# A change to a kernel

A Trainium2 kernel in Tile for eight cores. Each change is traced through the code before it is run; then its result is given, and at the end why.

## The inputs

From the reference program:

~~~python
D_MODEL = 1024
BATCH = 1
SEQ = 1024
DEPTH = 2
CHUNK = 64
N_META = 16
N_A_LAYERS = DEPTH // 2
N_B_LAYERS = DEPTH - N_A_LAYERS
GDN_HEADS = 8
GDN_HEAD_DIM = 128
GDN_WIDTH = GDN_HEADS * GDN_HEAD_DIM
CONV_WIDTH = 4
SB_HEADS = 16
SB_HEAD_DIM = 64
SB_WIDTH = SB_HEADS * SB_HEAD_DIM
SB_BLOCK = 128
D_FF = -(-(8 * D_MODEL) // (3 * 256)) * 256
GDN_IN_COLS = 4 * GDN_WIDTH + 2 * GDN_HEADS
EPS = 1e-6
kernel_name = "yoco_gdn_stickbreaking_hybrid"
_drawn_inputs = setup_float32
def setup_float32(seed: int = 0) -> dict:
    key = jax.random.key(0)
    ks = jax.random.split(key, 20)
    f32 = jnp.float32
    dense = lambda k, shape, fan_in: jax.random.normal(k, shape, f32) * (fan_in ** -0.5)
    gain = lambda k, shape: 1.0 + 0.02 * jax.random.normal(k, shape, f32)
    dt = jnp.exp(jax.random.uniform(ks[5], (N_A_LAYERS, GDN_HEADS), f32, math.log(1e-3), math.log(1e-1)))
    return {
        "x": jax.random.normal(ks[0], (BATCH, SEQ, D_MODEL), f32),
        "meta_tokens": jax.random.normal(ks[1], (N_META, D_MODEL), f32),
        "gdn_norm_g": gain(ks[2], (N_A_LAYERS, D_MODEL)),
        "gdn_w_in": dense(ks[3], (N_A_LAYERS, D_MODEL, GDN_IN_COLS), D_MODEL),
        "gdn_conv_w": dense(ks[4], (N_A_LAYERS, CONV_WIDTH, 3 * GDN_WIDTH), CONV_WIDTH),
        "gdn_a_log": jnp.log(jax.random.uniform(ks[6], (N_A_LAYERS, GDN_HEADS), f32, 1.0, 16.0)),
        "gdn_dt_bias": dt + jnp.log(-jnp.expm1(-dt)),
        "gdn_onorm_g": gain(ks[7], (N_A_LAYERS, GDN_HEAD_DIM)),
        "gdn_w_out": dense(ks[8], (N_A_LAYERS, GDN_WIDTH, D_MODEL), GDN_WIDTH),
        "kv_norm_g": gain(ks[9], (D_MODEL,)),
        "w_kv": dense(ks[10], (D_MODEL, 2 * SB_WIDTH), D_MODEL),
        "sb_norm_g": gain(ks[11], (N_B_LAYERS, D_MODEL)),
        "sb_w_q": dense(ks[12], (N_B_LAYERS, D_MODEL, SB_WIDTH), D_MODEL),
        "sb_w_o": dense(ks[13], (N_B_LAYERS, SB_WIDTH, D_MODEL), SB_WIDTH),
        "ffn_norm_g": gain(ks[14], (DEPTH, D_MODEL)),
        "ffn_w_gate_up": dense(ks[15], (DEPTH, D_MODEL, 2 * D_FF), D_MODEL),
        "ffn_w_down": dense(ks[16], (DEPTH, D_FF, D_MODEL), D_FF),
        "final_norm_g": gain(ks[17], (D_MODEL,)),
    }
def setup_float32(seed=0):
    import zlib
    import numpy as np
    out = dict(_drawn_inputs(seed))
    spreads = {}
    factors = {'gdn_onorm_g': 4.438,
     'kv_norm_g': 5.395,
     'sb_norm_g': 8.0,
     'ffn_norm_g': 3.021,
     'final_norm_g': 2.872}
    for name, (base, spread) in spreads.items():
        noise = np.random.default_rng([zlib.crc32(name.encode()), seed]).standard_normal(out[name].shape)
        drawn = base * np.exp(spread * noise) if base else spread * noise
        out[name] = __import__('jax').numpy.asarray(drawn.astype(out[name].dtype))
    for name, factor in factors.items():
        out[name] = (out[name] * factor).astype(out[name].dtype)
    return out
def setup_inputs():
    return {k: jnp.asarray(v).astype(jnp.bfloat16) for k, v in setup_float32(0).items()}
~~~

## The kernel

This version passes the check below. Parts that the changes do not touch are left out, as marked.

~~~python
from contextlib import ExitStack
import numpy as np
import concourse.bass as bass
import concourse.tile as tile
from concourse import mybir
from concourse.kernels.custom_comms.mesh import (
    tile_mesh_allgather_device,
    tile_mesh_alltoall_device,
)
FP = mybir.dt.float32
BF = mybir.dt.bfloat16
HF = mybir.dt.float16
AF = mybir.ActivationFunctionType
OP = mybir.AluOpType
D = 1024
L = 1152
NC_ = 9
EPS = 1e-6
DFF = 2816
GROUPS = [list(range(8))]
ASC = 1.0 / 16.0
NSLOT = 9
WARM = (6, 7, 6)
NSLOT2 = 7
DBG = 0
LNEXP = "natural_log_exp_and_others"
MANUAL = {mybir.EngineType.Activation}
def input_shard_spec():
    ax = ("core_a", "core_b", "hbm")
    return {"gdn_a_log": (None, ax), "gdn_dt_bias": (None, ax)}
def _consts():
    j = np.arange(128)[:, None]
    i = np.arange(128)[None, :]
    eye = (i == j).astype(np.float32)
    ones = np.ones((128, 128), np.float32)
    parts = [eye, ones, -(j >= i).astype(np.float32), -ones]
    parts.append(np.where(j < i, 0.0, -30000.0))
    parts.append((j < i).astype(np.float32))
    parts.append(np.where(j <= i, 0.0, -60000.0))
    for l in range(7):
        b = 1 << l
        cols = np.array([n for n in range(128) if n % (2 * b) < b])[None, :]
        m = (j // (2 * b) == cols // (2 * b)) & (j % (2 * b) >= b)
        parts.append(-m.astype(np.float32))
    parts.append(np.zeros((128, 64), np.float32))
    c16 = np.concatenate(parts, axis=1).astype(np.float16)
    c32 = np.concatenate([(j <= i).astype(np.float32), ones, eye], axis=1).astype(np.float32)
    return c16, c32
def kernel(tc, ins, outs):
    nc = tc.nc
    V, S, P, PE, SP = nc.vector, nc.scalar, nc.gpsimd, nc.tensor, nc.sync
    out = outs[0]
    c16_np, c32_np = _consts()
    c16_d = nc.inline_tensor(c16_np, name="kc16")
    c32_d = nc.inline_tensor(c32_np, name="kc32")
    pid_s = SP.partition_id()
    pid_p = P.partition_id()
    with tc.sbuf_pool(name="per", bufs=1) as per, tc.sbuf_pool(name="ring", bufs=1) as ringp, ExitStack() as top:
        c16 = per.tile([128, 11, 128], HF, name="c16")
        c32 = per.tile([128, 3, 128], FP, name="c32")
        ident = c16[:, 0, :]
        ones = c16[:, 1, :]
        ntri = c16[:, 2, :]
        nones = c16[:, 3, :]
        bigm = c16[:, 4, :]
        strict = c16[:, 5, :]
        bigi = c16[:, 6, :]
        pmask = [c16[:, 7 + l // 2, (l % 2) * 64 : (l % 2) * 64 + 64] for l in range(7)]
        triu32 = c32[:, 0, :]
        ones32 = c32[:, 1, :]
        ident32 = c32[:, 2, :]
        epst = per.tile([128, 1], FP, name="epst")
        V.memset(epst[:], EPS)
        mhalf = per.tile([128, 6], FP, name="mhalf")
        V.memset(mhalf[:], -0.5)
        hA = per.tile([128, 8, 130], FP, name="hA")
        hB = per.tile([128, 8, 130], FP, name="hB")
        snd1 = per.tile([128, 8, 130], HF, name="snd1")
        rcv1 = per.tile([128, 8, 130], HF, name="rcv1")
        def dump(ap):
            with tc.sbuf_pool(name="dbg", bufs=1) as dp:
                t = dp.tile([128, 1024], BF, name="dbgt")
                V.tensor_copy(t[:].rearrange("p (a b) -> p a b", b=128) if len(ap.shape) == 3 else t[:], ap)
                SP.dma_start(out=out[0, 0:128, :], in_=t[:])
        def keep_warm(ps, dep, n):
            for _ in range(n):
                PE.matmul(ps[:, 0:512].rearrange("p (a b) -> p a b", b=128), dep, c16[:, 0:4, :], start=True, stop=True)
        def slot(pool, tag, nbuf, src_list, cols, nk, gate):
            t = pool.tile([128, 4096], BF, name=tag, tag=tag, bufs=nbuf)
            v = t[:, 0 : nk * cols].rearrange("p (k c) -> p k c", c=cols)
            if gate is not None:
                P.tensor_copy(v[0:1, 0, 0:1], gate)
            for dst, src in src_list:
                SP.dma_start(out=v[:, dst[0] : dst[1], dst[2] : dst[3]], in_=src)
            return v
        ring1 = (ringp, "wsl", NSLOT)
        def load_rows(ring, w, b0, nb, gate=None):
            slots = []
            for b in range(b0, b0 + nb, 4):
                n = min(4, b0 + nb - b)
                srcs = [((0, n, 0, 1024), w[b * 128 : (b + n) * 128, :].rearrange("(k p) c -> p k c", p=128))]
                slots.append(slot(*ring, srcs, 1024, 4, gate))
            return slots
        def load_cols(ring, w, c0, ncols, gate=None, step=512):
            r = []
            for c in range(c0, c0 + ncols, step):
                r.append(slot(*ring, [((0, 8, 0, step), w[:, c : c + step].rearrange("(k p) c -> p k c", p=128))], step, 8, gate))
            return r
        def load_gu(ring, w, j0, j1, gate=None):
            r = []
            for j in range(j0, j1):
                srcs = [
                    ((0, 8, 0, 256), w[:, j * 256 : (j + 1) * 256].rearrange("(k p) c -> p k c", p=128)),
                    ((0, 8, 256, 512), w[:, DFF + j * 256 : DFF + (j + 1) * 256].rearrange("(k p) c -> p k c", p=128)),
                ]
                r.append(slot(*ring, srcs, 512, 8, gate))
            return r
        with tc.sbuf_pool(name="gdn", bufs=1, side="right") as g, tc.psum_pool(name="gps", bufs=1) as pp, ExitStack() as st:
            g1 = st.enter_context(tc.sbuf_pool(name="gdn1", bufs=1))
            mo = st.enter_context(ExitStack())
            mo.enter_context(tc.manual_schedule(engines=MANUAL))
            def psf(tag, nb):
                return pp.tile([128, 512], FP, name=tag, tag=tag, bufs=nb)
            def pj_():
                return psf("pj", 2)
            def iv_():
                return psf("iv", 4)
            def psh(dt=HF, tag="pj", nb=2):
                return pp.tile([128, 1024], dt, name=tag + "h", tag=tag, bufs=nb)
            wi = ins["gdn_w_in"]
            def wcols(c0, n, pid):
                return wi[0, :, bass.ds(pid * n + c0, n)].rearrange("(k p) c -> p k c", p=128)
            w_raw = g1.tile([128, 4, 8, 128], BF, name="w_raw")
            w_ab = g1.tile([128, 8, 2], BF, name="w_ab")
            xs = [g1.tile([128, 2, 1024], BF, name="xs%d" % i) for i in range(5)]
            vst = g1.tile([8, 128], BF, name="vst")
            vstc = g1.tile([12, 128], BF, name="vstc")
            vst2 = g1.tile([64, 128], BF, name="vst2")
            sc = g.tile([128, 2], BF, name="sc")
            onb = g1.tile([128, 128], BF, name="onb")
            xo = xs[4][:, 1, :]
            xm = g1.tile([16, 128], BF, name="xm")
            def xload(t):
                SP.dma_start(out=xs[t // 2][:, t % 2, :], in_=ins["x"][0, (t - 1) * 128 : t * 128, :])
            def wload(part):
                SP.dma_start(out=w_raw[:, part], in_=wcols(part * 1024, 128, pid_s))
            V.memset(xs[0][:, 0, :], 0.0)
            S.dma_start(out=c16[:, 0:2, :], in_=c16_d[:, 0:256].rearrange("p (a b) -> p a b", b=128))
            S.dma_start(out=vst[:], in_=ins["gdn_norm_g"][0, :].rearrange("(k p) -> k p", p=128))
            xload(1)
            SP.dma_start(out=xs[0][112:128, 0, :], in_=ins["meta_tokens"][:, :])
            xload(2)
            for u in range(2):
                SP.dma_start(out=w_ab[:, :, u : u + 1], in_=wcols(4096 + 8 * u, 1, pid_s))
            P.dma_start(
                out=vstc[:],
                in_=ins["gdn_conv_w"][0].rearrange("i (a c) -> (i a) c", c=1024)[:, bass.ds(pid_p * 128, 128)],
            )
            P.dma_start(out=sc[:, 0:1], in_=ins["gdn_a_log"][0:1, 0:1].partition_broadcast(128))
            P.dma_start(out=sc[:, 1:2], in_=ins["gdn_dt_bias"][0:1, 0:1].partition_broadcast(128))
            wload(1)
            SP.dma_start(out=c32[:], in_=c32_d[:, :].rearrange("p (a b) -> p a b", b=128))
            wload(0)
            xload(3)
            SP.dma_start(out=c16[:, 2:11, :], in_=c16_d[:, 256:1408].rearrange("p (a b) -> p a b", b=128))
            wload(2)
            for t in range(4, 9):
                xload(t)
            wload(3)
            SP.dma_start(out=onb[:], in_=ins["gdn_onorm_g"][0:1, :].partition_broadcast(128))
            for n, (nm, row) in enumerate(
                [("ffn_norm_g", 0), ("ffn_norm_g", 1), ("kv_norm_g", None), ("sb_norm_g", 0), ("final_norm_g", None)]
            ):
                src = ins[nm][:] if row is None else ins[nm][row, :]
                SP.dma_start(out=vst2[n * 8 : (n + 1) * 8, :], in_=src.rearrange("(k p) -> k p", p=128))
            SP.dma_start(out=xo, in_=ins["x"][0, bass.ds(pid_s * 128, 128), :])
            SP.dma_start(out=xm[:], in_=ins["meta_tokens"][bass.ds(pid_s * 2, 2), :].rearrange("t (k p) -> (t k) p", p=128))
            ident_b = g1.tile([128, 128], BF, name="ident_b")
            V.tensor_copy(ident_b[:], ident)
            S.preload_act_table_set(LNEXP)
            xT = g1.tile([128, 8, L], HF, name="xT")
            ssq = g.tile([128, NC_], FP, name="ssq")
            rs = g.tile([128, NC_], FP, name="rs")
            rsh = g.tile([128, NC_], FP, name="rsh")
            rb = [g1.tile([128, 384], FP, name="rb%d" % i) for i in range(3)]
            ab = g.tile([128, NC_, 2], FP, name="ab")
            diag = g1.tile([128, 12, 128], HF, name="diag")
            gv = g1.tile([128, 8], FP, name="gv")
            gvc = g1.tile([128, 12], FP, name="gvc")
            scf = g.tile([128, 2], FP, name="scf")
            nexpa = g.tile([128, 1], FP, name="nexpa")
            beta = g.tile([128, NC_], FP, name="beta")
            betah = g.tile([128, NC_], FP, name="betah")
            gg = g.tile([128, NC_], FP, name="gg")
            GG = g.tile([128, 2, NC_], FP, name="GG")
            nG = g.tile([128, NC_], FP, name="nG")
            eGL = g.tile([128, 2, NC_], FP, name="eGL")
            eG, egl = eGL[:, 0, :], eGL[:, 1, :]
            eglG = g.tile([128, NC_], FP, name="eglG")
            eG16 = g.tile([128, NC_], HF, name="eG16")
            mst = st.enter_context(ExitStack())
            mst.enter_context(tc.manual_schedule(engines={mybir.EngineType.PE, mybir.EngineType.Pool}))
            def xtile(t, after=None):
                xt = xs[t // 2][:, t % 2, :]
                lo = 0 if t else 96
                ps = psh(BF, "iv", 4)
                pst = ps[:].rearrange("p (k c) -> p k c", c=128)
                for k in range(8):
                    PE.transpose(pst[:, k, lo:128], xt[lo:128, k * 128 : (k + 1) * 128], ident_b[lo:128, lo:128])
# ... lines 210 to 214 left out
                junk = g1.tile([128, 1024], BF, name="junk", tag="junk", bufs=1)
                S.activation(junk[:], xt, AF.Square, accum_out=ssq[:, t : t + 1])
            def stats_a(gi):
                cs = slice(3 * gi, 3 * gi + 3)
                if gi == 0:
                    S.activation(rs[:, cs], ssq[:, cs], AF.Ln, bias=epst[:], scale=1.0 / D)
                    S.activation(rs[:, cs], rs[:, cs], AF.Exp, scale=-0.5)
                else:
                    P.tensor_scalar(rs[:, cs], ssq[:, cs], 1.0 / D, EPS, op0=OP.mult, op1=OP.add)
                    P.tensor_tensor(rs[:, cs], rs[:, cs], mhalf[:, 0:3], op=OP.pow)
                P.tensor_scalar(rsh[:, cs], rs[:, cs], 0.5, None, op0=OP.mult)
                pa = iv_()
                for q in range(3):
                    t = 3 * gi + q
                    for k in range(8):
                        PE.matmul(pa[:, 2 * q : 2 * q + 2], xT[:, k, t * 128 : (t + 1) * 128], w_ab[:, k, :], start=k == 0, stop=k == 7)
                V.tensor_tensor(
                    ab[:, cs, :], pa[:, 0:6].rearrange("p (q u) -> p q u", u=2), rs[:, cs].unsqueeze(2).to_broadcast([128, 3, 2]), op=OP.mult
                )
            def stats_b(gi):
                pr = iv_()
                for q in range(3):
                    c = 3 * gi + q
                    PE.matmul(pr[:, q * 128 : (q + 1) * 128], rs[:, c : c + 1].to_broadcast([128, 128]), ident32, start=True, stop=True)
                V.tensor_copy(rb[gi][:], pr[:, 0:384])
            def gates(c0, n):
                cs = slice(c0, c0 + n)
                sp_ = g.tile([128, 2, n], FP, name="spt%d" % c0)
                sa_ = g.tile([128, 2, n], FP, name="spa%d" % c0)
# ... lines 244 to 267 left out
            PB = [g.tile([128, 7, 3, 128], HF, name="PB%d" % i) for i in range(2)]
            pj = [g1.tile([128, L], HF, name="pj%d" % i) for i in range(3)]
# ... lines 270 to 274 left out
            def gv_T():
                pv = iv_()[:].bitcast(BF)
                PE.transpose(pv[:, 0:8], vst[:], ident_b[0:8, 0:8])
                V.tensor_copy(gv[:], pv[:, 0:8])
# ... lines 279 to 290 left out
            for n in (1, 4, 7, 10, 0, 3, 6, 9, 2, 5, 8, 11):
                V.tensor_scalar(diag[:, n, :], ident, gvc[:, n : n + 1], None, op0=OP.mult)
            next(g0)
            mst.close()
# ... lines 295 to 297 left out
            vec = per.tile([128, 48], FP, name="vec")
            def gains_T():
                pv = psh(BF)
                PE.transpose(pv[:, 0:40], vst2[0:40, :], ident_b[0:40, 0:40])
                S.copy(vec[:, 8:48], pv[:, 0:40])
                yield
            def gt(nm, gi, shape, dt=HF):
                return g.tile(shape, dt, name="%s_%d" % (nm, gi))
            def half(t, b, h):
                return t.rearrange("p c (n h b) -> p c n h b", h=2, b=b)[:, :, :, h, :]
            S32 = g.tile([128, 128], FP, name="S32")
            onh = g1.tile([128, 128], HF, name="onh")
            P.tensor_scalar(onh[:], onb[:], 0.5, None, op0=OP.mult)
            idb = ident.unsqueeze(1).to_broadcast([128, 3, 128])
            ST = {}
            TS = [dict() for _ in range(3)]
            def decay(gi):
                c0 = 3 * gi
                psE = iv_()
                PE.matmul(psE[:, 0:384].rearrange("p (c i) -> p c i", i=128), ident, bigi.unsqueeze(1).to_broadcast([128, 3, 128]), start=True, stop=False)
                E = gt("E", gi, [128, 3, 128])
                for q in range(3):
# ... lines 320 to 322 left out
                X = gt("X", gi, [128, 3, 128])
                Y = gt("Y", gi, [128, 3, 128])
# ... lines 325 to 327 left out
            def proj(gi):
                s0 = 112 if gi == 0 else 384 * gi
                s1 = 384 * (gi + 1)
                n = s1 - s0
# ... lines 332 to 337 left out
                def conv(part):
                    pc = pj_()
                    for i in range(4):
                        PE.matmul(pc[:, 0:n], diag[:, i * 3 + part, :], pj[part][:, s0 - 3 + i : s1 - 3 + i], start=i == 0, stop=i == 3)
                    th = g1.tile([128, 384], HF, name="th", tag="th", bufs=2)
                    S.activation(th[:, lo:384], pc[:, 0:n], AF.Tanh, scale=0.5)
                    V.scalar_tensor_tensor(qkv[part][:, lo:384], th[:, lo:384], 1.0, pc[:, 0:n], op0=OP.add, op1=OP.mult)
                    if part < 2:
                        sq = g1.tile([128, 384], BF, name="sq", tag="sq", bufs=2)
                        P.tensor_tensor(sq[:], qkv[part][:], qkv[part][:], op=OP.mult)
                        TS[gi]["sq%d" % part] = sq
# ... lines 349 to 361 left out
            def gate(gi):
                sg = gt("sg", gi, [128, 3, 128])
                TS[gi]["sg"] = sg
                for q in range(3):
# ... lines 366 to 369 left out
                    th = g1.tile([128, 384], HF, name="th", tag="th", bufs=2)
# ... lines 371 to 374 left out
            def inv(gi):
                T = TS[gi]
                c0 = 3 * gi
                qhT, khT, vT = T["qkv"]
                E, X, Y = T["E"], T["X"], T["Y"]
# ... lines 380 to 398 left out
                for q in range(3):
                    PE.matmul(pb[:, q * 128 : (q + 1) * 128], b16[:, q : q + 1].to_broadcast([128, 128]), ident, start=True, stop=True)
                kbT = g.tile([128, 384], HF, name="kbT", tag="kU%d" % gi, bufs=1)
                V.tensor_tensor(kbT[:], khT[:], pb[:, 0:384], op=OP.mult)
# ... lines 403 to 412 left out
                AT = gt("AT", gi, [128, 3, 128])
                V.tensor_tensor(AT[:], pA[:, 0:384].rearrange("p (c i) -> p c i", i=128), E[:], op=OP.mult)
                yield
                def extra(l):
                    if l == 0:
                        pk = psh(HF, "iv", 4)
                        pk3 = pk[:].rearrange("p (c i) -> p c i", i=128)
                        for q in range(3):
                            o = slice(q * 128, (q + 1) * 128)
                            PE.transpose(pk3[:, q, :], khT[:, o], ident)
                            PE.transpose(pk3[:, 4 + q, :], vT[:, o], ident)
                        T["pk3"] = pk3
                        kvt = xs[gi][:].bitcast(HF).rearrange("p a d -> p (a d)")[:, 0:768].rearrange("p (a c i) -> p a c i", a=2, c=3)
# ... lines 426 to 433 left out
                    if l == 2:
# ... lines 435 to 442 left out
                        for q in range(3):
                            PE.matmul(psG[:, q * 128 : (q + 1) * 128], eG16[:, c0 + q : c0 + q + 1].to_broadcast([128, 128]), ident, start=True, stop=True)
                        eGb = gt("eGb", gi, [128, 384])
                        S.copy(eGb[:], psG[:, 0:384])
# ... lines 447 to 449 left out
                for l in range(7):
# ... lines 451 to 465 left out
                    if l < 6:
                        pX = iv_()
                        px3 = pX[:, 0:192].rearrange("p (c n b) -> p c n b", c=3, b=b)
                        PE.matmul(px3, ident, half(X[:], b, 0), start=True, stop=False)
                        for q in range(3):
                            PE.matmul(px3[:, q], Y[:, q, :], half(Pl, b, 0)[:, q], start=False, stop=q == 2)
                    PE.matmul(py3, ident, half(Y[:], b, 1), start=True, stop=False)
                    for q in range(3):
                        PE.matmul(py3[:, q], Pl[:, q, :], half(Y[:], b, 1)[:, q], start=False, stop=q == 2)
# ... lines 475 to 482 left out
                nwT = gt("nwT", gi, [128, 3, 128])
                S.mul(nwT[:], pw[:, 0:384].rearrange("p (c i) -> p c i", i=128), -1.0)
                T["nwT"] = nwT
                pw = iv_()
                for q in range(3):
                    PE.matmul(pw[:, q * 128 : (q + 1) * 128], Y[:, q, :], T["Vb"][:, q, :], start=True, stop=True)
                Ub = g.tile([128, 3, 128], HF, name="Ub", tag="kU%d" % gi, bufs=1)
# ... lines 490 to 495 left out
            def finish(c, og, so):
                on = g.tile([128, 128], HF, name="on", tag="on", bufs=3)
                S.mul(on[:], og, so[:])
                pt = psh()
                PE.transpose(pt[:, 0:128], on[:], ident)
                if c == 0:
                    S.copy(snd1[:, :, 128:130], pt[:, 112:128].rearrange("p (r t) -> p r t", t=2))
                else:
                    S.copy(snd1[:, c - 1, 0:128], pt[:, 0:128])
                return on
            def scan(gi):
                T = TS[gi]
                for q in range(3):
# ... lines 509 to 514 left out
                    if c > 0:
                        PE.matmul(pu, T["nwT"][:, q, :], S16[:], start=True, stop=True)
                        U_ = g.tile([128, 128], HF, name="U", tag="U", bufs=2)
                        V.tensor_tensor(U_[:], pu, T["Ub"][:, q, :], op=OP.add)
                        U = U_[:]
                        PE.matmul(po, T["qdT"][:, q * 128 : (q + 1) * 128], S16[:], start=True, stop=False)
                    else:
                        U = T["Ub"][:, 0, :]
# ... lines 523 to 525 left out
                    if c < NC_ - 1:
                        PE.matmul(pS, T["Kd"][:, q, :], U, start=True, stop=True)
                        Sn = g.tile([128, 128], HF, name="S16", tag="S16", bufs=3)
                        if c == 0:
                            V.tensor_copy(Sn[:], pS)
                            V.tensor_copy(S32[:], pS)
                        else:
                            V.scalar_tensor_tensor(Sn[:], S32[:], egl[:, c : c + 1], pS, op0=OP.mult, op1=OP.add)
                            V.scalar_tensor_tensor(S32[:], S32[:], egl[:, c : c + 1], pS, op0=OP.mult, op1=OP.add)
                        ST["S16"] = Sn
                    PE.matmul(po, T["attnT"][:, q, :], U, start=c == 0, stop=True)
                    junk2 = g.tile([128, 128], BF, name="junk2", tag="junk2", bufs=2)
                    so = g.tile([128, 1], FP, name="so", tag="so", bufs=4)
# ... lines 539 to 546 left out
            def residual():
                ps = psh(BF)
                pst = ps[:].rearrange("p (k c) -> p k c", c=128)
                for k in range(8):
                    PE.transpose(pst[:, k, :], xo[:, k * 128 : (k + 1) * 128], ident_b[:])
                S.copy(hA[:, :, 0:128], pst)
                yield
                ps = psh(BF)
                PE.transpose(ps[:, 0:16], xm[:], ident_b[0:16, 0:16])
                S.copy(hA[:, :, 128:130], ps[:, 0:16].rearrange("p (t k) -> p k t", k=8))
                yield
            done = set()
            def seq(*items):
                for key, x in items:
                    yield from x
                    done.add(key)
            def drive(live, until=None):
                while live and until not in done:
                    for st_ in list(live):
                        need, gen = st_[0:2]
                        for _ in range(2 if len(st_) > 2 and "p2" not in done else 1):
                            if st_ in live and need <= done and next(gen, StopIteration) is StopIteration:
                                live.remove(st_)
            def decays(i, wait):
                for _ in range(wait):
                    yield
                decay(i)
                yield
            def prep(gi):
                for q in range(3):
                    xtile(3 * gi + q)
                    yield
                stats_a(gi)
                yield
                stats_b(gi)
                yield
            def delay(n):
                for _ in range(n):
                    yield
            def until(key):
                while key not in done:
                    yield
# ... lines 589 to 606 left out
            drive(streams, "i2")
            with tc.manual_schedule(engines={mybir.EngineType.PE}):
                drive(streams)
            for f in fins:
# ... lines 611 to 617 left out
        if DBG == 3:
            dump(snd1[:, :, 0:128])
            return
        tile_mesh_alltoall_device(tc, rcv1[:], snd1[:], replica_groups=GROUPS)
        dn1 = load_rows(ring2, ins["ffn_w_down"][0], 0, 12, rcv1[0:1, 0, 0:1])
        dn1 += load_rows(ring1, ins["ffn_w_down"][0], 12, 10)
# ... lines 624 to 626 left out
        MG = [(0, 3), (3, 6), (6, 8)]
        def gains(pool, h, n, specs):
            ts = [pool.tile([128, 8, 130], HF, name=nm) for nm, _ in specs]
            def cb(a, b):
                for t, (_, gi) in zip(ts, specs):
                    for m in range(a, b):
                        f = vec[:, gi * 8 + m : gi * 8 + m + 1]
                        if m % 2:
                            S.mul(t[:, m, 0:n], h[:, m, 0:n], f)
                        else:
                            V.tensor_scalar(t[:, m, 0:n], h[:, m, 0:n], f, None, op0=OP.mult)
            return ts, cb
        def out_proj(pool, pp, ws, rhs, n, hin, hout, scale, nk, cb, nm):
            sq = pool.tile([128, 8, 130], BF, name="sqh" + nm)
            for a, b in MG:
                ps = pp.tile([128, 512], FP, name="ps", tag="ps", bufs=7)
                for m in range(a, b):
                    o = ps[:, (m - a) * n : (m - a + 1) * n]
                    for k in range(nk):
                        PE.matmul(o, ws[k // 4][:, k % 4, m * 128 : (m + 1) * 128], rhs[:, k, 0:n], start=k == 0, stop=k == nk - 1)
                src = ps[:, 0 : (b - a) * n].rearrange("p (m t) -> p m t", t=n)
                V.scalar_tensor_tensor(hout[:, a:b, 0:n], src, scale, hin[:, a:b, 0:n], op0=OP.mult, op1=OP.add)
                if cb is not None:
                    cb(a, b)
                S.activation(sq[:, a:b, 0:n], hout[:, a:b, 0:n], AF.Square)
                if a == 0:
                    S.preload_act_table_set(LNEXP)
            return sq
        def rstd_of(pool, pp, sq, n, nm):
            ps = pp.tile([128, 512], FP, name="psr", tag="psr", bufs=1)
            for m in range(8):
                PE.matmul(ps[:, 0:n], ones, sq[:, m, 0:n], start=m == 0, stop=m == 7)
            r = pool.tile([128, 130], FP, name="rstd" + nm)
            S.activation(r[:, 0:n], ps[:, 0:n], AF.Ln, bias=epst[:], scale=1.0 / D)
            S.activation(r[:, 0:n], r[:, 0:n], AF.Exp, scale=-0.5)
            return r
        def ffn(pool, pp, hn, sq, h, hout, n, gu, dn, cb, nm):
            act = pool.tile([128, 22, 130], HF, name="act" + nm)
            r = None
            for j in range(11):
                pgt = pp.tile([128, 512], FP, name="ps", tag="ps", bufs=7)
                put = pp.tile([128, 512], FP, name="ps", tag="ps", bufs=7)
                for half_, ps in ((0, pgt), (1, put)):
                    for q in range(2):
                        for k in range(8):
                            c = half_ * 256 + q * 128
                            PE.matmul(ps[:, q * n : (q + 1) * n], gu[j][:, k, c : c + 128], hn[:, k, 0:n], start=k == 0, stop=k == 7)
                if r is None:
                    r = rstd_of(pool, pp, sq, n, nm)
                    rbc = r[:, 0:n].unsqueeze(1).to_broadcast([128, 2, n])
                gr = pool.tile([128, 2, 130], FP, name="gr" + nm, tag="gr" + nm, bufs=3)
                V.tensor_tensor(gr[:, :, 0:n], pgt[:, 0 : 2 * n].rearrange("p (q t) -> p q t", t=n), rbc, op=OP.mult)
                sl = pool.tile([128, 2, 130], FP, name="sl" + nm, tag="sl" + nm, bufs=3)
                S.activation(sl[:, :, 0:n], gr[:, :, 0:n], AF.Silu)
                P.tensor_tensor(sl[:, :, 0:n], sl[:, :, 0:n], rbc, op=OP.mult)
                V.scalar_tensor_tensor(
                    act[:, 2 * j : 2 * j + 2, 0:n],
                    sl[:, :, 0:n],
                    ASC,
                    put[:, 0 : 2 * n].rearrange("p (q t) -> p q t", t=n),
                    op0=OP.mult,
                    op1=OP.mult,
                )
            return out_proj(pool, pp, dn, act, n, h, hout, 1.0 / ASC, 22, cb, nm + "d")
        mid = top.enter_context(tc.sbuf_pool(name="mid", bufs=1, side="right"))
        snd2 = mid.tile([128, 8, 388], HF, name="snd2")
        rcv2 = mid.tile([128, 8, 388], HF, name="rcv2")
        snd3 = mid.tile([128, 8, 128], HF, name="snd3")
        rcv3 = mid.tile([128, 8, 128], HF, name="rcv3")
        with tc.sbuf_pool(name="la", bufs=1, side="right") as pool, tc.psum_pool(name="laps", bufs=1) as pp, tc.manual_schedule(engines={mybir.EngineType.Activation, mybir.EngineType.PE}):
            (hn1,), cb1 = gains(pool, hB, 130, [("hn1", 1)])
            sq1 = out_proj(pool, pp, w_out, rcv1, 130, hA, hB, 1.0, 8, cb1, "o1")
            (hk, hq), cb2 = gains(pool, hA, 130, [("hk", 3), ("hq", 4)])
            sq2 = ffn(pool, pp, hn1, sq1, hB, hA, 130, gu1, dn1, cb2, "f1")
            r = None
            for which, ws, src, n, c0 in ((0, wkv[0:2], hk, 130, 0), (1, wkv[2:4], hk, 130, 130), (2, wq, hq, 128, 260)):
                for a, b in MG:
                    ps = pp.tile([128, 512], FP, name="ps", tag="ps", bufs=7)
                    for m in range(a, b):
                        for k in range(8):
                            PE.matmul(
                                ps[:, (m - a) * n : (m - a + 1) * n],
                                ws[m // 4][:, k, (m % 4) * 128 : (m % 4 + 1) * 128],
                                src[:, k, 0:n],
                                start=k == 0,
                                stop=k == 7,
                            )
                    if r is None:
                        r = rstd_of(pool, pp, sq2, 130, "kv")
                        S.preload_act_table_set("softplus")
                    sv = ps[:, 0 : (b - a) * n].rearrange("p (m t) -> p m t", t=n)
                    rbc = r[:, 0:n].unsqueeze(1).to_broadcast([128, b - a, n])
                    V.scalar_tensor_tensor(snd2[:, a:b, c0 : c0 + n], sv, 0.125 if which == 2 else 1.0, rbc, op0=OP.mult, op1=OP.mult)
            keep_warm(pp.tile([128, 512], FP, name="ps", tag="ps", bufs=7), snd2[:, 5, 260:388], WARM[1])
        if DBG == 4:
            dump(hA[:, :, 0:128])
            return
        tile_mesh_alltoall_device(tc, rcv2[:], snd2[:], replica_groups=GROUPS)
        gate2 = rcv2[0:1, 0, 0:1]
        wo = load_rows(ring1, ins["sb_w_o"][0], 0, 8, gate2)
        gu2 += load_gu(ring2, ins["ffn_w_gate_up"][1], 4, 7, gate2)
        gu2 += load_gu(ring1, ins["ffn_w_gate_up"][1], 7, 11, gate2)
        dn2 = load_rows(ring1, ins["ffn_w_down"][1], 0, 8, gate2)
        with tc.sbuf_pool(name="att", bufs=1, side="right") as ap_:
            Vt = ap_.tile([128, 9, 128], HF, name="Vt")
            km = ap_.tile([128, 16], HF, name="km")
            vm = ap_.tile([128, 16], HF, name="vm")
            V.tensor_copy(km[:].rearrange("p (s t) -> p s t", t=2), rcv2[:, :, 128:130])
            V.tensor_copy(vm[:].rearrange("p (s t) -> p s t", t=2), rcv2[:, :, 258:260])
            with tc.psum_pool(name="aps", bufs=1) as pp:
                pt = pp.tile([128, 8, 128], HF, name="pt", tag="pt", bufs=1)
                pt2 = pp.tile([128, 8, 128], HF, name="pt2", tag="pt2", bufs=1)
                for s in range(8):
                    PE.transpose(pt[:, s, :], rcv2[:, s, 130:258], ident)
                PE.transpose(pt2[0:16, 0, :], vm[:], ident)
                V.tensor_copy(Vt[:, 0:8, :], pt[:])
                V.tensor_copy(Vt[0:16, 8, :], pt2[0:16, 0, :])
            blocks = []
            for gq in range(2):
                for b in list(range(4 * gq + 3, -1, -1)) + [8]:
                    q0 = max(b, 4 * gq) * 128 if b < 8 else gq * 512
                    blocks.append((gq, b, q0, (gq + 1) * 512 - q0))
            sps = {}
            cums = {}
            def zmm(ps, gq, b, q0, n, stop):
                np_ = 128 if b < 8 else 16
                for h in range(2):
                    kt = rcv2[h * 64 : (h + 1) * 64, b, 0:128] if b < 8 else km[h * 64 : (h + 1) * 64, :]
                    qs = rcv2[h * 64 : (h + 1) * 64, q0 // 128 : (q0 + n) // 128, 260:388]
                    PE.matmul(ps[0:np_, h, 0:n].rearrange("p (s t) -> p s t", t=128), kt, qs, start=True, stop=stop)
            tpath = {x[0:2] for x in blocks if x[1] < 8 and x[1] >= (0 if x[0] == 0 else 4)}
            def logsum(ps, gq, b, n, np_, start):
                diag_ = b < 8 and b >= 4 * gq
                cum = cums.get((gq, b))
                for h in range(2):
                    PE.matmul(ps[0:np_, h, 0:n], ntri[0:np_, 0:np_], sps[gq, b][0:np_, h, 0:n], start=start, stop=cum is None and not diag_)
                    if cum is not None:
                        ct, cn = cum
                        PE.matmul(ps[0:np_, h, n - cn : n], nones[:, 0:np_], ct[:, h, :], start=False, stop=not diag_)
                    if diag_:
                        PE.matmul(ps[0:np_, h, 0:128], ident, bigm, start=False, stop=True)
            with tc.psum_pool(name="zps", bufs=1) as pp:
                pos = [pp.tile([128, 512], FP, name="po%d" % i) for i in range(2)]
                prev = None
                late = []
                def flush():
                    gq, b, n, np_ = late.pop(0)
                    ps = pp.tile([128, 2, 512], FP, name="z", tag="z", bufs=3)
                    logsum(ps, gq, b, n, np_, True)
                    V.tensor_copy(sps[gq, b][0:np_], ps[0:np_, :, 0:n])
                for gq, b, q0, n in blocks:
                    np_ = 128 if b < 8 else 16
                    ps = pp.tile([128, 2, 512], FP, name="z", tag="z", bufs=3)
                    zmm(ps, gq, b, q0, n, True)
                    sp = ap_.tile([128, 2, n], HF, name="sp%d_%d" % (gq, b))
                    S.activation(sp[0:np_], ps[0:np_, :, 0:n], AF.Softplus)
                    if b < 8 and b >= 4 * gq:
                        V.tensor_tensor(sp[:, :, 0:128], sp[:, :, 0:128], strict.unsqueeze(1).to_broadcast([128, 2, 128]), op=OP.mult)
                    sps[gq, b] = sp
                    if b == 4 * gq + 3:
                        cu, pn = sp, n
                        if (gq, b) in tpath:
                            cu = ap_.tile([128, 2, n], HF, name="cu%d_%d" % (gq, b))
                            P.tensor_copy(cu[:], sp[:])
                        prev = (cu, n)
                    else:
                        cums[gq, b] = prev
                        if b < 8:
                            pt_, pn = prev
                            cu = ap_.tile([128, 2, n], HF, name="cu%d_%d" % (gq, b))
                            if n > pn:
                                V.tensor_copy(cu[:, :, 0 : n - pn], sp[:, :, 0 : n - pn])
                            V.tensor_tensor(cu[:, :, n - pn : n], sp[:, :, n - pn : n], pt_[:], op=OP.add)
                            prev = (cu, n)
                    if (gq, b) in tpath:
                        late.append((gq, b, n, np_))
                    if len(late) > 2 or (late and (gq, b) not in tpath):
                        flush()
                while late:
                    flush()
                la_ = [x for x in blocks if x[1] == 8] + [x for x in blocks if x[0:2] not in tpath and x[1] < 8][::-1]
                lb_ = [x for x in blocks if x[0] == 0 and x[0:2] in tpath][::-1] + [x for x in blocks if x[0] == 1 and x[0:2] in tpath][::-1]
                order = [la_.pop(0), la_.pop(0)]
                while la_ or lb_:
                    if la_:
                        order.append(la_.pop(0))
                    for _ in range(2):
                        if lb_:
                            order.append(lb_.pop(0))
                left = [5, 9]
                first = [True, True]
                pend = []
                def oacc():
                    gq, b, q0, n, np_, w = pend.pop(0)
                    left[gq] -= 1
                    qo = q0 - gq * 512
                    for h in range(2):
                        PE.matmul(
                            pos[gq][h * 64 : (h + 1) * 64, qo : qo + n],
                            Vt[0:np_, b, h * 64 : (h + 1) * 64],
                            w[0:np_, h, 0:n],
                            start=first[gq],
                            stop=left[gq] == 0,
                        )
                    first[gq] = False
                    if left[gq] == 0:
                        V.tensor_copy(snd3[:, 4 * gq : 4 * gq + 2, :].rearrange("p s t -> p (s t)"), pos[gq][:, 0:256])
                        S.copy(snd3[:, 4 * gq + 2 : 4 * gq + 4, :].rearrange("p s t -> p (s t)"), pos[gq][:, 256:512])
                for gq, b, q0, n in order:
                    np_ = 128 if b < 8 else 16
                    ps = pp.tile([128, 2, 512], FP, name="z", tag="z", bufs=3)
                    if (gq, b) in tpath:
                        zmm(ps, gq, b, q0, n, True)
                        V.tensor_tensor(ps[0:np_, :, 0:n], ps[0:np_, :, 0:n], sps[gq, b][0:np_], op=OP.add)
                    else:
                        zmm(ps, gq, b, q0, n, False)
                        logsum(ps, gq, b, n, np_, False)
                    w = sps[gq, b]
                    S.activation(w[0:np_, :, 0:n], ps[0:np_, :, 0:n], AF.Exp)
                    pend.append((gq, b, q0, n, np_, w))
                    if len(pend) > 2:
                        oacc()
                while pend:
                    oacc()
                keep_warm(pos[0], snd3[:, 7, :], WARM[2])
        if DBG == 5:
            dump(snd3[:])
            return
        tile_mesh_alltoall_device(tc, rcv3[:], snd3[:], replica_groups=GROUPS)
        dn2 += load_rows(ring1, ins["ffn_w_down"][1], 8, 14, rcv3[0:1, 0, 0:1])
        with tc.sbuf_pool(name="lb", bufs=1, side="right") as pool:
            mine = pool.tile([128, 8, 128], BF, name="mine")
            every = pool.tile([128, 8, 1024], BF, name="every")
            with tc.psum_pool(name="lbps", bufs=1) as pp, tc.manual_schedule(engines={mybir.EngineType.Activation, mybir.EngineType.PE}):
                (hn2,), cb3 = gains(pool, hB, 128, [("hn2", 2)])
                sq3 = out_proj(pool, pp, wo, rcv3, 128, hA, hB, 1.0, 8, cb3, "o2")
                (hf,), cb4 = gains(pool, hA, 128, [("hf", 5)])
                sq4 = ffn(pool, pp, hn2, sq3, hB, hA, 128, gu2, dn2, cb4, "f2")
                pt = pp.tile([128, 8, 128], HF, name="ptf", tag="ps", bufs=7)
                pr = pp.tile([128, 512], FP, name="psr", tag="psr", bufs=1)
                for m in range(8):
                    PE.transpose(pt[:, m, :], hf[:, m, 0:128], ident)
                for m in range(8):
                    PE.matmul(pr[:, 0:1], sq4[:, m, 0:128], ones[:, 0:1], start=m == 0, stop=m == 7)
                r = pool.tile([128, 1], FP, name="rfin")
                S.activation(r[:], pr[:, 0:1], AF.Ln, bias=epst[:], scale=1.0 / D)
                S.activation(r[:], r[:], AF.Exp, scale=-0.5)
                V.tensor_scalar(mine[:, 0:5, :], pt[:, 0:5, :], r[:], None, op0=OP.mult)
                S.mul(mine[:, 5:8, :], pt[:, 5:8, :], r[:])
            tile_mesh_allgather_device(
                tc, every[:], mine[:].rearrange("p m t -> p (m t)"), "R p f -> S p R f", replica_groups=GROUPS
            )
            SP.dma_start(out=out[0].rearrange("(r p) f -> p r f", p=128), in_=every[:])
~~~

## The check

Each version is built for the chip and then run in the instruction-level simulator with its race detector on. The run must end, and the outputs must be finite and agree with the reference within bounds. A version can fail by a data race, a semaphore race, a deadlock, NaN or inf, wrong values, a read of memory that it has not written, or a refusal by the build. The simulator fills memory that was never written with NaN and refuses most reads of bytes that still belong to an earlier tile. Tile gives a tile its slot at its first write; tiles of one tag take their slots in the order in which the code first writes them, while other ready work may be reordered; a deadlock over slots is found when the kernel is built.

## Change 1, to the kernel above

~~~diff
--- before.py
+++ after.py
@@ -3,10 +3,8 @@
 import concourse.bass as bass
 import concourse.tile as tile
 from concourse import mybir
-from concourse.kernels.custom_comms.mesh import (
-    tile_mesh_allgather_device,
-    tile_mesh_alltoall_device,
-)
+from concourse.kernels.custom_comms.mesh import tile_mesh_alltoall_device
+from concourse.libnrt import PhysicalAddress, get_dma_mask_from_physical, logical_to_physical_core_id
 FP = mybir.dt.float32
 BF = mybir.dt.bfloat16
 HF = mybir.dt.float16
@@ -862,18 +860,33 @@
                 sq3 = out_proj(pool, pp, wo, rcv3, 128, hA, hB, 1.0, 8, cb3, "o2")
                 (hf,), cb4 = gains(pool, hA, 128, [("hf", 5)])
                 sq4 = ffn(pool, pp, hn2, sq3, hB, hA, 128, gu2, dn2, cb4, "f2")
-                pt = pp.tile([128, 8, 128], HF, name="ptf", tag="ps", bufs=7)
+                pt = pp.tile([128, 4, 128], HF, name="ptf", tag="ps", bufs=7)
+                pt2 = pp.tile([128, 4, 128], HF, name="ptf2", tag="ps", bufs=7)
                 pr = pp.tile([128, 512], FP, name="psr", tag="psr", bufs=1)
                 for m in range(8):
-                    PE.transpose(pt[:, m, :], hf[:, m, 0:128], ident)
+                    PE.transpose((pt if m < 4 else pt2)[:, m % 4, :], hf[:, m, 0:128], ident)
                 for m in range(8):
                     PE.matmul(pr[:, 0:1], sq4[:, m, 0:128], ones[:, 0:1], start=m == 0, stop=m == 7)
                 r = pool.tile([128, 1], FP, name="rfin")
                 S.activation(r[:], pr[:, 0:1], AF.Ln, bias=epst[:], scale=1.0 / D)
                 S.activation(r[:], r[:], AF.Exp, scale=-0.5)
-                V.tensor_scalar(mine[:, 0:5, :], pt[:, 0:5, :], r[:], None, op0=OP.mult)
-                S.mul(mine[:, 5:8, :], pt[:, 5:8, :], r[:])
-            tile_mesh_allgather_device(
-                tc, every[:], mine[:].rearrange("p m t -> p (m t)"), "R p f -> S p R f", replica_groups=GROUPS
-            )
+                V.tensor_scalar(mine[:, 0:4, :], pt[:, :, :], r[:], None, op0=OP.mult)
+                S.mul(mine[:, 4:8, :], pt2[:, :, :], r[:])
+            with tc.collective(replica_groups=GROUPS, shared_outs=[every[:]], sems=1) as cc:
+                (recv,) = cc.sems
+                for arm in tc.SwitchCoreId([mybir.EngineType.Pool], n=128):
+                    me = arm.logical % 8
+                    dst = logical_to_physical_core_id(arm.logical - me, arm.node_id_4)
+                    mask = get_dma_mask_from_physical(int(arm) % 128, dst)
+                    pa = PhysicalAddress.from_phys(dst, node_id=arm.node_id_4)
+                    cc.remote_dma(
+                        every[:, me, :],
+                        mine[:].rearrange("p m t -> p (m t)"),
+                        remote_sem=recv,
+                        pid=pa.pnc,
+                        routing_id=pa.rid,
+                        dma_engine_mask=mask,
+                    )
+                    if me == 0:
+                        cc.wait_inc(recv, 8 * bin(mask).count("1"), acquire=[every[:]])
             SP.dma_start(out=out[0].rearrange("(r p) f -> p r f", p=128), in_=every[:])
~~~

### Trace

1. The hunks in order.
 - Imports: the all-gather helper goes; `PhysicalAddress`, `get_dma_mask_from_physical` and `logical_to_physical_core_id` come in.
 - `ptf` becomes two tiles, `ptf` and `ptf2`, each [128, 4, 128] HF, tag `ps`, 7 buffers. Tiles m = 0..3 go to `pt`, m = 4..7 to `pt2`.
 - The final scaling splits 4/4 instead of 5/3: VectorE writes `mine[:, 0:4]`, ScalarE writes `mine[:, 4:8]`.
 - The all-gather is replaced by a collective with one semaphore `recv`, a switch over core ids on Pool, one remote DMA per arm from `mine` into `every[:, me, :]`, and a wait in the arm with `me == 0`.
 - The last line, the store of `every` to `out[0]`, is unchanged.

2. PSUM of the new transposes. One tile is 4 × 128 × 2 bytes = 1024 bytes per partition, padded to one 2 KiB bank. Tag `ps` holds 7 banks and `psr` 1, so 8 of 8. No new tag appears, so the space is unchanged.

3. Slots. Is there a cycle once two tiles are asked for in place of one? The last `out_proj` in `ffn` writes three `ps` tiles, for MG (0,3), (3,6) and (6,8). Each is read by the `V.scalar_tensor_tensor` into `hout`, which waits on nothing later in PE order. The 22 gate and up tiles before them are read by `gr` and `act`. `pt` and `pt2` therefore take slots whose readers come earlier in the code. ScalarE, in manual order, runs `cb4` and the squares before the `Ln`, and the transposes need only `hf`. No wait runs backwards, so no slot cycle.

4. Transposes by index. m = 0 writes `pt[:, 0]`, m = 3 `pt[:, 3]`, m = 4 `pt2[:, 0]`, m = 7 `pt2[:, 3]`. Each output run is 128 elements of 2 bytes, even and word-aligned, so the paired 2-byte writes that the Trainium skill's PSUM page describes land at their own addresses. HF input gives HF output, with `ident` in HF.

5. Scaling. `pt[:, :, :]` is [128, 4, 128] against `mine[:, 0:4, :]`; `pt2` is the same against `mine[:, 4:8, :]`. Together they cover all eight m. Each reads PSUM and writes SBUF, legal for VectorE and ScalarE. The two engines now read different banks, where before both read the one bank of `ptf`. `r` is written by the `Exp` before either. The Python name `pt2` was used earlier in the attention block, but that object is dead here. This half closes.

6. Semantics of the removed call. The all-gather with "R p f -> S p R f" filled `every[:, R, :]` on each receiver S: eight blocks on each of eight cores. Its local wait made the whole of `every` ready before the store on every core.

7. Destinations by hand, for logical cores 0..7.
 - Logical 0: `me` = 0, `dst` is the physical id of logical 0, and it writes `every[:, 0, :]`.
 - Logical 3: `me` = 3, `arm.logical - me` = 0, so `dst` is again logical 0, and it writes `every[:, 3, :]` there.
 - Logical 7: `me` = 7, 7 − 7 = 0, `dst` is logical 0, block 7.
 The expression `arm.logical - me` is the first core of the eight for every `me`. There is no loop over receivers in the arm, and only one `cc.remote_dma`. So eight blocks land on core 0 and none on cores 1 to 7.

8. Core 0 alone. Blocks 0..7 are disjoint, each 1024 BF elements; `mine` flattened as `(m t)` is also 1024. All 8192 elements per partition are written, 16 KiB. May a peer write into `every` while core 0 still uses those bytes for an older tile? `shared_outs=[every[:]]` declares the buffer to the collective, whose ready signals peers wait for. The printed code shows nothing against it.

9. The count on core 0. The wait is `8 * bin(mask).count("1")`, with `mask` taken from the self route, source equal to `dst`. Could a peer's mask have another population? `mask = get_dma_mask_from_physical(int(arm) % 128, dst)` does depend on the source. If all eight populations equal p, the total is 8p and the wait is exact; the value is returned by a function whose body is not shown. Each data increment of a DMA follows its data, per the Trainium skill's DMA page, so a full total means all blocks landed. An unequal population would hang or pass early, but nothing printed establishes one. This stays open, as a minor doubt.

10. The source `mine`. Pool sends it only after both scalings, which Tile can follow since `mine` is an operand of `cc.remote_dma`. `every` is acquired on core 0 by `acquire=[every[:]]` before the SP store. Remote writes here meet no crossbar transpose: every transpose nearby is on PE.

11. Cores 1 to 7. Who writes `every` there? Search of the printed lines: `every = pool.tile([128, 8, 1024], BF, name="every")` makes it, and the only writer named is `cc.remote_dma(every[:, me, :], ...)`, whose destination is core 0's memory by step 7. No memset and no copy exists. The wait sits under `if me == 0`, so these cores also wait for no data.

12. The reader on those cores. `SP.dma_start(out=out[0].rearrange("(r p) f -> p r f", p=128), in_=every[:])` stands outside the switch and outside any condition on the core. It runs on all eight cores and reads all 16 KiB per partition. On core 5, all eight blocks were never written under the name `every`. Even block 5, its own, went to core 0 only.

13. What those bytes hold. The `lb` pool is entered after the `att` pool on the same side has closed, and earlier `la` used that side as well. So the bytes are old tiles' data, or have never been written at all. The check refuses most reads of bytes that still belong to an earlier tile and fills unwritten bytes with NaN. Either way the read in step 12 is of memory the version has not written.

14. Could the store be harmless because only core 0's output counts? The addressing looks intended that way: only `me == 0` waits. If only that core's `out` is compared, values would agree. However, the read of unwritten memory occurs during the run on seven cores, and it is itself listed as a failure. Declaring `every` in `shared_outs` may satisfy the build's bookkeeping, but it puts no bytes there.

15. Ranking. The PSUM split is sound, and core 0's gather is sound if the masks have equal population. The certain defect is the unconditional store of `every` on cores 1 to 7, met at the last instruction on every schedule. It should show first as a read of unwritten or stale bytes; NaN or wrong values in those cores' outputs would be the later form. The forecast is failure by that read, with a real residue of doubt for a check that looks only at core 0.

Verdict before the run: it reads memory that it has not written, or goes out of bounds (chance of passing: 30 in 100).

### Result

The version read memory that it had not written, or went out of bounds.

~~~text
concourse.bass_interp.WorkerFailure: Worker process crashed during simulation: 4 (exit code 1), 8 (exit code 1)
Worker 4 raised RuntimeError: Attempt to read data for sbuf tensor every_3071 (id: 305) accessed memory that's potentially conflicting with
- PB0_195 (line 266, id: 49)
- PB1_196 (line 266, id: 50)
- sp0_1_2773 (line 779, id: 278)
- cu0_1_2776 (line 794, 
~~~

## Trying a fix

Steps 11 to 13 found it. Worker 4 reads `every_3071` in the unconditional store and meets bytes of `PB0_195`, `PB1_196` (line 266), `sp0_1_2773` (779) and `cu0_1_2776` (794); the list is cut. The fixed `dst` must become eight destinations, because every core still stores `every`.

~~~diff
--- before.py
+++ after.py
@@ -877,16 +877,19 @@
                 for arm in tc.SwitchCoreId([mybir.EngineType.Pool], n=128):
                     me = arm.logical % 8
-                    dst = logical_to_physical_core_id(arm.logical - me, arm.node_id_4)
-                    mask = get_dma_mask_from_physical(int(arm) % 128, dst)
-                    pa = PhysicalAddress.from_phys(dst, node_id=arm.node_id_4)
-                    cc.remote_dma(
-                        every[:, me, :],
-                        mine[:].rearrange("p m t -> p (m t)"),
-                        remote_sem=recv,
-                        pid=pa.pnc,
-                        routing_id=pa.rid,
-                        dma_engine_mask=mask,
-                    )
-                    if me == 0:
-                        cc.wait_inc(recv, 8 * bin(mask).count("1"), acquire=[every[:]])
+                    here = int(arm) % 128
+                    total = 0
+                    for peer in range(8):
+                        dst = logical_to_physical_core_id(arm.logical - me + peer, arm.node_id_4)
+                        mask = get_dma_mask_from_physical(here, dst)
+                        pa = PhysicalAddress.from_phys(dst, node_id=arm.node_id_4)
+                        cc.remote_dma(
+                            every[:, me, :],
+                            mine[:].rearrange("p m t -> p (m t)"),
+                            remote_sem=recv,
+                            pid=pa.pnc,
+                            routing_id=pa.rid,
+                            dma_engine_mask=mask,
+                        )
+                        total += bin(get_dma_mask_from_physical(dst, here)).count("1")
+                    cc.wait_inc(recv, total, acquire=[every[:]])
             SP.dma_start(out=out[0].rearrange("(r p) f -> p r f", p=128), in_=every[:])
~~~

Each sender now writes block `me` on all eight receivers, so the store reads only written bytes. Each receiver counts the populations of the eight masks that lead to it, which also meets the doubt of step 9. No space is added. The risks are eight sends in one arm and the unseen mask function: a total that differs from the real increments would hang or race. Both seem smaller than the cured fault. Chance of passing: 77 in 100.

The patched version passed the check.

The patched version passes, with eight sends from each core, and with `total` summed over the eight masks that lead to that core; it was not run on a chip. The patch cures the fault: all eight cores receive every block before the store. It gives up the gather to one core, with 64 sends in place of 8. "must become eight destinations" is too strong: storing `every` only on logical core 0 would also remove the bad read, untried.

## Why change 1 failed

The deciding rule is the check's own: it refuses most reads of bytes that still belong to an earlier tile, this store's among them. The wait under `me == 0` could not help the other cores, since the join pads their count and a count brings no data. Before the change, `tile_mesh_allgather_device` filled all of `every` on each core.

On a chip the store would copy stale bytes into `out` on seven cores; core 0's values are untouched by that. If only core 0's result counts, only the checker objects to that store's stale read.

The trace in hindsight. The forecast was right. Steps 7, 11 and 12 decided it, and they hold. Step 13 left open old tiles' data or bytes never written; the message settles it as old tiles' bytes. Step 14's question, whether only core 0's output is compared, stays open: the patched version fills `every` on all eight cores, so its pass does not tell. Step 9's equal populations of `mask` rested on a function not shown, and no run tests `8 * bin(mask).count("1")` alone. The patched version does not need them to be equal, since it sums the masks of all eight sources.

To carry over. When an all-gather is replaced by sends that reach fewer cores or fewer blocks, list for each core who writes each block of the receive buffer, and check every read that still runs of a block that its core does not receive.
